# A change to a kernel

A Trainium2 kernel in raw Bass. Each change is traced through the code before it is run; then its result is given, and at the end why.

## The inputs

From the reference program:

~~~python
D_MODEL = 1024
BATCH = 1
SEQ = 256
DEPTH = 1
PLE_DIM = 256
EPS = 1e-6
SSD_HEADS = 16
SSD_HEAD_DIM = 64
SSD_INNER = SSD_HEADS * SSD_HEAD_DIM
SSD_GROUPS = 2
SSD_STATE = 64
SSD_CONV = 4
SSD_CHUNK = 128
SSD_CONV_CH = SSD_INNER + 2 * SSD_GROUPS * SSD_STATE
ATT_HEADS = 16
ATT_HEAD_DIM = 64
ATT_INNER = ATT_HEADS * ATT_HEAD_DIM
MOBA_BLOCK = 256
MOBA_TOPK = 3
MOBA_QCHUNK = 16
ROPE_THETA = 10000.0
IN_SPLITS = (SSD_INNER, SSD_CONV_CH, SSD_HEADS, ATT_INNER, ATT_INNER, ATT_INNER, D_MODEL, D_MODEL)
IN_WIDTH = 7440
N_GROUPS = 4
EXPERTS_PER_GROUP = 8
TOPK_IN_GROUP = 2
D_EXPERT = 256
HY_WIDTH = 512
HY_ORDER = 2
SHORT_CONV = 3
FILTER_EMB = 33
FILTER_HIDDEN = 64
DECAY_TARGET = 1e-2
FAST_DECAY = 0.3
SLOW_DECAY = 1.5
MIN_DECAY = math.log(DECAY_TARGET) / SLOW_DECAY
MAX_DECAY = math.log(DECAY_TARGET) / FAST_DECAY
MLA_HEADS = 8
QK_NOPE = 64
QK_ROPE = 32
QK_DIM = QK_NOPE + QK_ROPE
V_DIM = 64
Q_LORA = 384
KV_LORA = 256
ATTN_WIDTH = MLA_HEADS * V_DIM
def setup_inputs(seed=0):
    out = dict(first_inputs(seed))
    for name, value in second_inputs(seed + 1).items():
        if name != "x":
            out[name + "_2"] = value
    return out
def setup_inputs(seed=0):
    import zlib
    import numpy as np
    out = dict(_drawn_inputs(seed))
    spreads = {}
    factors = {'b_router_group': 8.0,
     'b_router_expert': 3.567,
     'ple_norm_w': 6.897,
     'g_norm_2': 8.0,
     'b_gate_2': 8.0,
     'b_short_2': 8.0,
     'b_f1_2': 8.0,
     'freq_1_2': 8.0,
     'b_f2_2': 8.0,
     'freq_2_2': 8.0,
     'hy_bias_2': 3.079,
     'g_cq_2': 64.0,
     'g_ckv_2': 64.0,
     'g_qn_2': 64.0,
     'g_kn_2': 64.0}
    for name, (base, spread) in spreads.items():
        noise = np.random.default_rng([zlib.crc32(name.encode()), seed]).standard_normal(out[name].shape)
        drawn = base * np.exp(spread * noise) if base else spread * noise
        out[name] = __import__('jax').numpy.asarray(drawn.astype(out[name].dtype))
    for name, factor in factors.items():
        out[name] = (out[name] * factor).astype(out[name].dtype)
    return out
~~~

## The kernel

This version passes the check below. Parts that the changes do not touch are left out, as marked.

~~~python
import math
from collections import deque
from contextlib import ExitStack, nullcontext
import numpy as np
import concourse.bass as bass
from concourse import mybir
F32 = mybir.dt.float32
F32R = mybir.dt.float32r
I32 = mybir.dt.int32
U32 = mybir.dt.uint32
ALU = mybir.AluOpType
ACT = mybir.ActivationFunctionType
AX = mybir.AxisListType
L = 256
D = 1024
# ... lines 16 to 20 left out
CAP = 32
# ... lines 22 to 33 left out
def constants():
# ... lines 35 to 41 left out
    one["iota"] = np.tile(np.arange(float(CAP)), (128, 1))
    half = np.arange(32, dtype=np.float32)
# ... lines 44 to 60 left out
    lo, hi = math.log(1e-2) / 1.5, math.log(1e-2) / 0.3
# ... lines 62 to 77 left out
        self.sem, self.n, self.value, self.passed = sem, 0, {}, {}
    def mark(self, *events, by=1):
        self.n += by
        for event in events:
            self.value[event] = self.n
        return by
    def after(self, e, event):
        return 1 if isinstance(e, Counting) else self.value[event]
    def wait_ge(self, e, *events):
        if isinstance(e, Counting):
            return
        v = max([self.value[event] for event in events], default=self.n)
        if self.passed.get(e.engine, 0) < v:
            self.passed[e.engine] = v
            e.wait_ge(self.sem, v)
# ... lines 93 to 104 left out
class Ring:
    def __init__(self, e, banks, where):
        self.e, self.banks, self.where = e, banks, where
        self.of, self.i, self.held = range(8), 0, {}
    def take(self, name, drainer, at=None):
        if at is None:
            at = self.of[self.i % len(self.of)]
            self.i += 1
        if at in self.held:
            signal, event = self.held[at]
            signal.wait_ge(self.e, event)
        self.held[at] = (drainer, name)
        self.where[name] = at
        return self.banks[at]
# ... lines 119 to 126 left out
def program(nc, A, out):
    ctx = ExitStack()
    with ctx:
        signal = lambda name: Signal(ctx.enter_context(nc.semaphore(name)))
        sb = lambda name, shape, dt=F32: ctx.enter_context(nc.sbuf_tensor(name, shape, dt))
        mm, ac, ve, po = signal("s_mm"), signal("s_ac"), signal("s_ve"), signal("s_po")
        hi, lo = signal("s_hi"), signal("s_lo")
# ... lines 134 to 153 left out
        X = sb("X", [128, 2, D])
        c1 = sb("c1", [128, sum(n for _, n in CONSTS + CONSTS1)])
        C = {}
# ... lines 157 to 173 left out
        where = {}
        pb = lambda name: banks[where[name]]
        banks_fb = lambda i: banks[where["fallback"][i]]
        ident = C["ident"]
        anw, mnw, snw, gw, sums = (sm(8) for _ in range(5))
# ... lines 179 to 192 left out
        mark = spos[0]
        ang, rn, rr, cosv, sinv = (sm(2, 32) for _ in range(5))
        dt, e1, u1, m1, dA, d1, r1 = (sm(2, 16) for _ in range(7))
# ... lines 196 to 199 left out
        lg = sm(2, 36)
        mark, spos[0] = spos[0], mark
# ... lines 202 to 207 left out
        cs, flag = sm(16), sm(1, dt=I32)
        rg, rg_turned, rf2 = sm(2), sm(2), sm(2)
        most, any_ = sm(1), sm(1)
        hs8 = [sm(2, 8), sm(2, 8)]
        mh8, nhq = sm(2, 8), sm(2, 8)
        wr = sb("wr", [128, 8, 36])
        WR = tuple(x[:, 0:288].rearrange("p (c n) -> p c n", c=8) for x in HD_)
# ... lines 215 to 230 left out
        OT, MT = (tuple(arena_r[:, o:o + 2048].rearrange("p (c l) -> p c l", c=8) for o in (hi_at, 0))
# ... lines 232 to 237 left out
        iota, hyb = C["iota"], rt_[0:1, 1024:2048]
        XNh, XNl = (x.rearrange("p c l -> p (c l)").rearrange("p (t d) -> p t d", t=2) for x in HT)
        lgT = sg_[0:36, 0:256]
        XG = [x.rearrange("p (c e) -> p c e", c=8) for x in (X.rearrange("p t d -> p (t d)"), arena[:, 6144:8192])]
        P = [cv_r[:, o:o + 512].rearrange("p (t e l) -> p t e l", t=2, e=8) for o in (0, 512)]
# ... lines 243 to 246 left out
        sel, slot, over = (HDf[1][:, o:o + 64].rearrange("p (t e) -> p t e", t=2) for o in (1088, 1152, 1216))
# ... lines 248 to 279 left out
        KK = arena[:, 15168:16704].rearrange("p (t d) -> p t d", t=2)
# ... lines 281 to 304 left out
        w_in, wso, wao, wo, w2, wpl, wpg, wuq, wukv, whn, wa2, wo2 = (m2(n) for n in (
# ... lines 306 to 309 left out
        tiles, chunk_at, last_in = [], {}, {}
# ... lines 311 to 350 left out
        ring, buffer_of, held_before, held_last = deque(), {}, {}, {}
# ... lines 352 to 374 left out
        def tile_parts(k):
            c, n = tiles[k]["shape"]
            return tuple(x[:, tiles[k]["slot"], 0:c * n].rearrange("p (c n) -> p c n", c=c) for x in (WH, WL))
        def tile_flat(k):
            c, n = tiles[k]["shape"]
            s = tiles[k]["slot"]
# ... lines 381 to 391 left out
                    before = tiles[self.k]["before"]
# ... lines 393 to 416 left out
        def tensor(e):
            ring = Ring(e, banks, where)
            todo = Steps()
            def mul(o, l, r, start=True, stop=True):
                return e.matmul(o, l, r, start=start, stop=stop, skip_group_check=True)
            def mul3(o, l, r, start, stop):
                mul(o, l[0], r[0], start, False)
                mul(o, l[1], r[0], False, False)
                return mul(o, l[0], r[1], False, stop)
            def turn(o, i):
                k = i.shape[0]
                return e.transpose(o, i, ident[0:k, 0:k])
            def gemm_chunk(name, key, c, o, lhs, ready, turned=False):
                k, j, last = chunk_at[key][c]
# ... lines 431 to 450 left out
            def channels(key, names, n, ready, drainers, within=None):
                o = [ring.take(name, by) for name, by in zip(names, drainers)]
                for c in range(8):
                    k, j, last = chunk_at[key][c]
                    lo.wait_ge(e, k)
# ... lines 456 to 468 left out
            def transposed(name, src, kc, turned=False, rows="(p c)", ready=None):
                for j in range(0, kc, 2):
# ... lines 471 to 480 left out
                    ins.then_inc(mm.sem, mm.mark((name, "T", j)))
# ... lines 482 to 488 left out
            turn(ring.take("colp", ve)[:, 0:114], rows[0:114, :]).then_inc(mm.sem, mm.mark("colp"))
# ... lines 490 to 496 left out
            turn(o[:, 16:32], dtT[:, 128:256]).then_inc(mm.sem, mm.mark("dt"))
# ... lines 498 to 508 left out
            turn(o[:, 0:128], XBC[:, 8, 0:128]).then_inc(mm.sem, mm.mark("bn"))
# ... lines 510 to 514 left out
            mul(o[:, 32:48], one, dA[:, 0, :]).then_inc(mm.sem, mm.mark("cum"))
            gemm(("v", 0), ("v", 0), HT, "n1", (ve, ac), [where[("xs", t, 0)] for t in range(2)])
            for n, src in (("q", Q), ("k", K)):
                ve.wait_ge(e, (n, 0), (n, 1))
                for j0 in range(0, 8, 2):
# ... lines 520 to 524 left out
                    ins.then_inc(mm.sem, mm.mark((n + "T", j0)))
# ... lines 526 to 535 left out
            for g, by in enumerate((ve, ac)):
                o = ring.take(("pv", g), by)
                mul(o[:, :], BN, XE[:, g * 512:g * 512 + 512]).then_inc(mm.sem, mm.mark(("pv", g)))
# ... lines 539 to 558 left out
            def values(h):
# ... lines 560 to 567 left out
                mul(held_o[1][:, hc:hc + 64], pv[:, 256:384], V[:, 1, h * 64:h * 64 + 64], False, True).then_inc(
# ... lines 569 to 590 left out
            def attended_T(js):
                for j in js:
# ... lines 593 to 598 left out
                    ins.then_inc(mm.sem, mm.mark(("oT", "T", j)))
            def states(t, g):
# ... lines 601 to 605 left out
                if t == 1:
# ... lines 607 to 609 left out
                    mul(o[:, :], XBC[g * 64:g * 64 + 64, 9, 128:256], PV[g * 64:g * 64 + 64, :]).then_inc(
                        mm.sem, mm.mark(("yi", g)))
            def halves_T(name, src, half, ready):
                ve.wait_ge(e, ready)
                for j in (4 * half, 4 * half + 2):
                    o = ring.take((name, "T", j), ve)
                    for c in (j, j + 1):
                        for t in range(2):
                            o_ = (c - j) * 256 + t * 128
                            ins = turn(o[:, o_:o_ + 128], src[:, t, c * 128:c * 128 + 128])
                    ins.then_inc(mm.sem, mm.mark((name, "T", j)))
            ring.of, ring.i = range(6), 0
# ... lines 622 to 633 left out
            ring.of = range(8)
# ... lines 635 to 638 left out
            gemm(("wso", 0), ("wso", 0), HT, "yT", (ve, ve))
            def gemm_around(key, lhs, ready, at, between):
                o = [ring.take((key, t), ve) for t in range(2)]
                for c in range(8):
                    gemm_chunk(key, key, c, o, lhs, ready)
                    if c == at:
# ... lines 645 to 661 stand in the diff
            ring.of, ring.i = [i for i in [*apart, where["lg"]] if i not in acc], 0
            o = ring.take("lgT", ve)
            ac.wait_ge(e, "lg")
            for t in range(2):
                ins = turn(o[:, t * 36:t * 36 + 36], lgT[:, t * 128:t * 128 + 128])
            ins.then_inc(mm.sem, mm.mark("lgT"))
            for i in range(4):
                mul(held_acc[i][:, :], ident, X[:, i // 2, 512 * (i % 2):512 * (i % 2) + 512], True, False).then_inc(
                    mm.sem, mm.mark("x acc"))
            o = ring.take("rank", ve)
            ve.wait_ge(e, "sel")
            mul(o[:, 0:32], C["tri"], sel[:, 0, :])
# ... lines 674 to 691 stand in the diff
                o = ring.take(("pt", q), ve)
                for t in range(2):
                    turn(o[:, t * 128:t * 128 + 128], pv[t])
                ve.wait_ge(e, "comb")
                for t in range(2):
                    ins = mul(o[:, 256:260], pv[t], comb[:, t, 4 * q:4 * q + 4], t == 0, t == 1)
# ... lines 698 to 700 left out
                i = buffer_of[name]
                d_expert[i].wait_ge(e, name)
                return held[i].rearrange("p (c n) -> p c n", c=chunks)
            def first(q, m):
# ... lines 705 to 714 stand in the diff
                                  held_tile((m, q, g), 8)[:, c, :], c == 0, c == 7)
                ins.then_inc(mm.sem, mm.mark((m, q)))
            def hidden_T(q):
                o = ring.take(("hid", q), ve)
                ve.wait_ge(e, ("gu", q))
                for c in range(2):
                    ins = turn(o[:, c * 128:c * 128 + 128], HG[q % 2][:, c:c + 255:2])
                ins.then_inc(mm.sem, mm.mark(("hid", q)))
            def down(q):
                o = [ring.take(("yb", q, h), ve, at=yb[h]) for h in range(2)]
                ve.wait_ge(e, ("hid", q))
                for h in range(2):
                    for c in range(2):
                        for g in range(4):
                            ins = mul(o[h][CAP * g:CAP * g + CAP, :], HGT[q % 2][:, c, CAP * g:CAP * g + CAP],
                                      held_tile(("down", q, g), 2)[:, c, 512 * h:512 * h + 512], c == 0, c == 1)
                    ins.then_inc(mm.sem, mm.mark(("down", q, h), *([("down", q)] if h else [])))
            def scatter(q):
                ve.wait_ge(e, ("pt", q))
                for h in range(2):
                    ve.wait_ge(e, ("yb", q, h))
                    for t in range(2):
                        for y in (YH, YL):
                            ins = mul(held_acc[2 * t + h][:, :], PTt[q % 4][:, t * 128:t * 128 + 128],
                                      y[:, 512 * h:512 * h + 512], False, q == 7 and y is YL)
                    ins.then_inc(mm.sem, mm.mark(("sc", q, h)))
            def filter_layer(n, wgt, src):
                o = ring.take(("fh", n), ve)
                mul(o[0:64, 0:256], wgt, src).then_inc(mm.sem, mm.mark(("fh", n)))
# ... lines 744 to 771 left out
            def overflow():
                where["fallback"] = tuple(ring.of)
                fb = [banks[i] for i in ring.of]
                ve.wait_ge(e, "flag")
                with e.If(e.value_load(flag[0:1, :], min_val=0, max_val=1) > 0):
                    e.wait_ge(ac.sem, ac.after(e, ("px", 1, 1)))
                    e.wait_ge(ve.sem, ve.after(e, ("px", 1, 0)))
                    for c in range(8):
                        if c >= 2:
                            e.wait_ge(fac.sem, fac.after(e, ("T", c - 2)))
                        for i, x in enumerate(XNs):
                            for t in range(2):
                                ins = turn(fb[c % 2][:, i * 256 + t * 128:i * 256 + t * 128 + 128],
                                           x[:, t, slice(c, c + 127 * 8 + 1, 8)])
                        ins.then_inc(fmm.sem, fmm.mark(("T", c)))
                    e.wait_ge(fac.sem, fac.after(e, ("T", 7)))
                    for x in range(32):
# ... lines 789 to 791 left out
                        for j in range(2):
                            for f in range(2):
                                for c in range(8):
                                    for p_ in range(2):
                                        ins = mul(fb[j][:, 256 * f:256 * f + 256], FGU[j][:, c, f:f + 255:2],
# ... lines 797 to 799 left out
                        for t in range(2):
                            for h in range(2):
                                for c in range(2):
                                    ins = mul(fb[h][:, :], FHID[:, c, t * 128:t * 128 + 128],
                                              FD[:, c, 512 * h:512 * h + 512], c == 0, c == 1)
                            ins.then_inc(fmm.sem, fmm.mark(("down", x, t)))
# ... lines 806 to 818 stand in the diff
                slots(q)
# ... lines 820 to 825 stand in the diff
                if q == 1:
                    d_late.wait_ge(e, "in")
                    o = ring.take("col2", ve)
                    turn(o[0:64, 0:4], rows2[:, :])
                    turn(o[:, 4:22], rows3[:, :]).then_inc(mm.sem, mm.mark("col2"))
# ... lines 831 to 842 left out
                if q == 1:
                    d_c2.wait_ge(e, "in")
                    d_filt.wait_ge(e, "in")
                    filter_layer(0, f1[:, :], C["zT"][0:33, :])
# ... lines 847 to 864 left out
            def gate_rows(t, chunks):
                for c in chunks:
                    k, j, last = chunk_at[("wpg", 1)][c]
                    lo.wait_ge(e, k)
# ... lines 869 to 873 left out
            def rows_of(j, t):
# ... lines 875 to 878 left out
                if t:
                    ins.then_inc(mm.sem, mm.mark(("ng", "T", j)))
# ... lines 881 to 1039 left out
        def scalar(e):
# ... lines 1041 to 1046 left out
                    if tiles[k]["before"] is not None:
                        mm.wait_ge(e, ("tile", tiles[k]["before"]))
                    elif k >= dense_again:
                        i = held_split + 2 * emptied.index(tiles[k]["slot"])
# ... lines 1051 to 1058 left out
            def high(name, dst, kc, w=None, after=None, first=0):
                if after:
                    mm.wait_ge(e, after)
                for j in range(first, kc, 2):
                    m = min(2, kc - j)
                    mm.wait_ge(e, (name, "T", j))
                    h_ = dst[0][:, j:j + m, :]
                    ps = pb((name, "T", j))[:, 0:m * 256].rearrange("p (c l) -> p c l", c=m)
                    if w is None:
                        e.activation(h_, ps, ACT.Copy).then_inc(ac.sem, ac.mark((name, "hi", j)))
# ... lines 1069 to 1072 left out
            def drain(name, dst, f, n=512, by=None):
                for t in range(2):
                    mm.wait_ge(e, (name, t))
                    scale = 1.0 if by is None else by[:, t:t + 1]
                    e.activation(dst[:, t, :], pb((name, t))[:, 0:n], f, scale=scale).then_inc(ac.sem, ac.mark((name, t)))
            def drain_t(name, dst):
                mm.wait_ge(e, name)
                e.activation(dst, pb(name)[:, 0:dst.shape[1]], ACT.Copy).then_inc(ac.sem, ac.mark(name))
            def filled(name, c):
# ... lines 1082 to 1086 left out
                if name == ("z", 0):
                    drain(name, Z[:, :, 0:512], ACT.Copy)
                elif name == ("z", 1):
                    drain(name, Z[:, :, 512:1024], ACT.Copy)
                elif name[0] == "g":
                    mm.wait_ge(e, ("s", 15))
                    drain(name, (GS, GA)[i // 2][:, :, 512 * (i % 2):512 * (i % 2) + 512], ACT.Copy)
                elif name == "cq":
                    ve.wait_ge(e, ("ks", 7), "rg")
                    drain(name, CQ, ACT.Copy, 384, rg)
                elif name == "ck":
                    ve.wait_ge(e, ("z", 1))
                    drain(name, CK, ACT.Copy, 288, rg)
# ... lines 1100 to 1133 left out
            for i, gs in enumerate(((0, 1, 2, 3), (4, 5, 6, 7), (9, 8))):
                weights(chunk_at[("cx", i)][0][0] + 1)
                weights(used(("cx", i)))
                if i == 2:
                    mm.wait_ge(e, "dtT")
                    e.activation(dtT, pb("dtT")[0:16, 0:256], ACT.Copy).then_inc(ac.sem, ac.mark("dtT"))
# ... lines 1140 to 1150 left out
            ve.wait_ge(e, "e1")
            e.activation(e1, e1, ACT.Exp).then_inc(ac.sem, ac.mark("e1"))
# ... lines 1153 to 1166 left out
            for n, dst in (("qT", QT), ("kT", KT)):
                for j0 in (2, 6):
                    mm.wait_ge(e, (n, j0))
                    e.activation(dst[:, j0:j0 + 2, :], pb((n, j0))[:, :].rearrange("p (j l) -> p j l", j=2),
                                 ACT.Copy).then_inc(ac.sem, ac.mark((n, j0)))
# ... lines 1172 to 1176 left out
            e.activation(CB[:, 1:4:2, :], pb(("cb", 1))[:, 0:256].rearrange("p (i l) -> p i l", i=2),
                         ACT.Copy).then_inc(ac.sem, ac.mark(("cb", 1)))
            mm.wait_ge(e, ("pv", 1))
            e.activation(PV[64:128, :], pb(("pv", 1))[64:128, :], ACT.Copy).then_inc(ac.sem, ac.mark(("pv", 1)))
            weights(used(("v", 1)))
            d_wr.wait_ge(e, "in")
            e.activation(WR[0][:, :, :], wr[:, :, :], ACT.Copy).then_inc(ac.sem, ac.mark("wr"))
# ... lines 1184 to 1205 left out
            for k in range(5):
# ... lines 1207 to 1215 left out
                if k in (1, 2):
                    high("oT", OT, 4 * k, after=("pv1", 15), first=4 * k - 4)
# ... lines 1218 to 1233 left out
            high("yT", HT, 8, snw, after=(("g", 3), 1))
# ... lines 1235 to 1237 left out
            high("mT", MT, 4, after=(("wao", 1), 1))
            weights(used(("wso", 1)))
            high("mT", MT, 8, first=4)
            weights(used_before(("wo", 0), 4))
# ... lines 1242 to 1248 stand in the diff
            mm.wait_ge(e, "lg")
            e.activation(lgT, pb("lg")[0:36, 0:256], ACT.Copy).then_inc(ac.sem, ac.mark("lg"))
            po.wait_ge(e, ("rs", "nm"))
            for t in range(2):
                e.activation(XNh[:, t, :], X[:, t, :], ACT.Copy, scale=ss[:, t:t + 1]).then_inc(
                    ac.sem, ac.mark(("xh", t), "xh"))
# ... lines 1255 to 1257 left out
                    ac.sem, ac.mark("ge"))
            ve.wait_ge(e, "w1")
            e.activation(w1[:, :, 1:2], w1[:, :, 1:2], ACT.Exp).then_inc(ac.sem, ac.mark("w1"))
            def gather(q, j):
# ... lines 1262 to 1272 stand in the diff
                        e.wait_ge(fmm.sem, fmm.after(e, ("T", c)))
                        for i in range(2):
                            ins = e.activation(FT[i][:, c, :], banks_fb(c % 2)[:, i * 256:i * 256 + 256], ACT.Copy,
                                               scale=mnw[:, c:c + 1])
                        ins.then_inc(fac.sem, fac.mark(("T", c)))
# ... lines 1278 to 1287 left out
            def spectrum(c):
                _, _, o_, _ = SPECTRA[c]
                mm.wait_ge(e, ("ks", c - 1))
                e.activation((KI, KR)[c // 4][:, 0, o_ * 512:o_ * 512 + 512], pb(("ks", c - 1))[:, :], ACT.Copy).then_inc(
                    ac.sem, ac.mark(("ks", c - 1)))
# ... lines 1293 to 1298 stand in the diff
                if q == 0:
                    cst2, flat = A["cst2"], lambda n: A[n].rearrange("a k n -> (a k) n")
                    for cut in (slice(0, 1024), slice(2112, cst2.shape[1])):
# ... lines 1302 to 1309 left out
                if q == 7:
                    for i in range(2):
                        mm.wait_ge(e, ("px", i, 1))
                        e.activation(PX[1][:, 512 * i:512 * i + 512], pb(("px", i, 1))[:, :], ACT.Copy).then_inc(
# ... lines 1314 to 1317 left out
                for h in range(2):
                    mm.wait_ge(e, ("down", q, h))
                    sl = slice(512 * h, 512 * h + 512)
                    e.activation(YH[:, sl], pb(("yb", q, h))[:, :], ACT.Copy, scale=cs[:, q:q + 1]).then_inc(
# ... lines 1322 to 1325 left out
                if q == 1:
                    mm.wait_ge(e, "pT")
                    e.activation(PT_, pb("pT")[:, :].rearrange("p (c l) -> p c l", c=2), ACT.Copy).then_inc(
# ... lines 1329 to 1333 left out
            for i in range(2):
                mm.wait_ge(e, ("sc", 7, i))
                e.activation(X[:, 0, 512 * i:512 * i + 512], pb(("acc", i))[:, :], ACT.Copy).then_inc(
# ... lines 1337 to 1340 left out
            e.activation(XN[:, 0, :], X[:, 0, :], ACT.Square, accum_out=ss[:, 0:1]).then_inc(ac.sem, ac.mark(("sq", "np")))
# ... lines 1342 to 1345 left out
            def gate(i, t):
# ... lines 1347 to 1349 left out
                e.activation(SG[:, t, :], pb((("wpg", i), t))[:, :], ACT.Sigmoid, scale=ss[:, t:t + 1]).then_inc(
# ... lines 1351 to 1375 left out
            def conv_T(i):
                mm.wait_ge(e, ("u", i, 1))
                e.activation(U[:, 1, i, :], pb(("u", i, 1))[:, :], ACT.Copy).then_inc(ac.sem, ac.mark(("u", i, 1)))
# ... lines 1379 to 1383 left out
            mm.wait_ge(e, ("ng", "T", 6))
            for t in range(2):
                e.activation(X[:, t, :], XN[:, t, :], ACT.Copy, scale=norm_of["nf"][:, t:t + 1]).then_inc(
# ... lines 1387 to 1421 left out
            for i in range(2):
# ... lines 1423 to 1425 left out
                e.activation(h8(KK[:, 1, 384 * i:384 * i + 384], 96)[:, :, 0:64], ps[:, :, 0:64], ACT.Copy).then_inc(
                    ac.sem, ac.mark(("kk", i)))
                e.activation(h8(V2[:, 1, 256 * i:256 * i + 256], 64), ps[:, :, 64:128], ACT.Copy).then_inc(
                    ac.sem, ac.mark((("kv", i), 1)))
            mm.wait_ge(e, ("ckT", "T", 0))
# ... lines 1431 to 1456 left out
            def heads(h):
# ... lines 1458 to 1464 left out
                e.activation(KH[:, s, :], pb(("hd", h))[0:96, 256:512], ACT.Copy).then_inc(ac.sem, ac.mark(("hd", h)))
# ... lines 1466 to 1495 left out
        def vector(e):
# ... lines 1497 to 1643 left out
            e.scalar_tensor_tensor(out=e1, in0=m1, scalar=-2.0, in1=dt, op0=ALU.mult, op1=ALU.add).then_inc(
                ve.sem, own("e1"))
            ac.wait_ge(e, "e1")
            e.tensor_scalar(u1, e1, 1.0, None, ALU.add).then_inc(ve.sem, own("u1"))
# ... lines 1648 to 1695 left out
            ac.wait_ge(e, "wr")
            e.tensor_tensor(WR[1][:, :, :], wr[:, :, :], WR[0][:, :, :].bitcast(F32), ALU.subtract).then_inc(
                ve.sem, own("wr"))
# ... lines 1699 to 1711 left out
            def divided(h):
                ac.wait_ge(e, ("e", h))
                for t in range(2):
# ... lines 1715 to 1718 left out
                    e.tensor_tensor(hd(O[:, t, (h - 7) * 64:(h + 1) * 64]), hd(pb(("o", h // 8, t))[:, :]),
                                    rs.unsqueeze(2).to_broadcast([128, 8, 64]), ALU.mult).then_inc(
# ... lines 1721 to 1799 left out
            for i in range(2):
# ... lines 1801 to 1808 left out
                if i == 0:
                    low("yT", HT, 8, snw)
            for i in range(2):
                for t in range(2):
                    cut = slice(512 * i, 512 * i + 512)
# ... lines 1814 to 1820 left out
                if i == 0:
                    weights(used(("wso", 0)))
                    weights(used_before(("wso", 1), 4))
                    low("mT", MT, 4)
            low("mT", MT, 8, first=4)
            weights(used(("wso", 1)))
            weights(used_before(("wo", 0), 4))
            def residual(name, i, event):
                for t in range(2):
# ... lines 1830 to 1836 stand in the diff
            residual(("wo", 1), 1, ("x mix", 1))
            ve.wait_ge(e, ("x mix", 1))
            e.memset(g8, -3.0e38).then_inc(ve.sem, own("g8"))
            norm_sum("nm", X, cv_[:, :])
            low("nm", HT, 8, mnc, first=4)
            rnm = norm_of["nm"]
            def gather_low(t):
                ac.wait_ge(e, ("xh", t))
                e.scalar_tensor_tensor(out=XNl[:, t, :], in0=X[:, t, :], scalar=rnm[:, t:t + 1],
                                       in1=XNh[:, t, :].bitcast(F32), op0=ALU.mult, op1=ALU.subtract).then_inc(
                    ve.sem, ve.mark(("xl", t)))
            po.wait_ge(e, ("rs", "nm"))
# ... lines 1849 to 1854 left out
            for t in range(2):
                e.scalar_tensor_tensor(out=lg[:, t, 4:36], in0=pb("lgT")[:, t * 36 + 4:t * 36 + 36],
                                       scalar=rnm[:, t:t + 1], in1=rb[:, 4:36], op0=ALU.mult, op1=ALU.add).then_inc(
                    ve.sem, ve.mark("lgT", "lg"))
# ... lines 1859 to 1867 left out
            e.tensor_tensor(goh, iota[:, 0:4].unsqueeze(1).to_broadcast([128, 2, 4]),
                            gf[:, :, 0:1].to_broadcast([128, 2, 4]), ALU.is_equal).then_inc(ve.sem, own("goh"))
            ve.wait_ge(e, "goh", "lg")
# ... lines 1871 to 1873 left out
            e.tensor_tensor(by_group(es), by_group(lg[:, :, 4:36]), chosen, ALU.mult).then_inc(ve.sem, own("es"))
# ... lines 1875 to 1887 left out
            for i, o_ in enumerate((o1, o2)):
                e.tensor_tensor(o_, iota[:, 0:8].unsqueeze(1).to_broadcast([128, 2, 8]),
                                ef[:, :, i:i + 1].to_broadcast([128, 2, 8]), ALU.is_equal).then_inc(ve.sem, own("o12"))
            ve.wait_ge(e, "o12")
            e.tensor_tensor(e8, o1, o2, ALU.add).then_inc(ve.sem, own("both"))
            ve.wait_ge(e, "both")
            e.tensor_tensor(by_group(sel), chosen, in_group(e8), ALU.mult).then_inc(ve.sem, own("sel"))
            e.tensor_tensor(ge, g8[:, :, 0:4], gm[:, :, 0:1].to_broadcast([128, 2, 4]), ALU.subtract).then_inc(
                ve.sem, own("ge"))
            e.tensor_tensor(w1[:, :, 1:2], em[:, :, 1:2], em[:, :, 0:1], ALU.subtract).then_inc(ve.sem, own("w1"))
            gather_low(0)
            mm.wait_ge(e, "rank")
            e.tensor_tensor(sel, pb("rank")[:, 0:64].rearrange("p (t e) -> p t e", t=2), sel, ALU.mult).then_inc(
# ... lines 1901 to 1916 stand in the diff
                kv = KF[t][:, i * 512:i * 512 + 512]
                mm.wait_ge(e, ("kf", n))
                d_c2.wait_ge(e, "in")
                e.tensor_tensor(kv, pb(("kf", n))[:, :], C["decay"][:, t * 512:t * 512 + 512], ALU.mult).then_inc(
                    ve.sem, ve.mark(("kf", n)))
                if t == 0 and i % 2 == 0:
                    d_hyb.wait_ge(e, "in")
                    ve.wait_ge(e, ("kf", n))
# ... lines 1925 to 1932 stand in the diff
            ac.wait_ge(e, "ge", "w1")
            e.reciprocal(gs_, gs_).then_inc(ve.sem, own("gs"))
            e.tensor_scalar(w1[:, :, 0:1], w1[:, :, 1:2], 1.0, None, ALU.add).then_inc(ve.sem, own("w1b"))
# ... lines 1936 to 1940 left out
            e.tensor_tensor(w1, w1, gs_.unsqueeze(2).to_broadcast([128, 2, 2]), ALU.mult).then_inc(ve.sem, own("w1e"))
            ve.wait_ge(e, "w1e")
            for i, o_ in enumerate((o1, o2)):
                e.tensor_tensor(o_, o_, w1[:, :, i:i + 1].to_broadcast([128, 2, 8]), ALU.mult).then_inc(
                    ve.sem, own("o12b"))
            ve.wait_ge(e, "o12b")
# ... lines 1947 to 1961 stand in the diff
                    for x in range(32):
                        e.wait_ge(fac.sem, fac.after(e, x))
                        e.tensor_tensor(FHID, FSU, banks_fb(1)[:, :].rearrange("p (f l) -> p f l", f=2), ALU.mult).then_inc(
                            fve.sem, fve.mark(("hid", x)))
                        for t in range(2):
                            e.wait_ge(fmm.sem, fmm.after(e, ("down", x, t)))
                            for h in range(2):
                                av = pb(("acc", 2 * t + h))[:, :]
                                part = sg_[:, 0:512]
                                e.tensor_scalar(part, banks_fb(h)[:, :], over[:, t, x:x + 1], None, ALU.mult).then_inc(
# ... lines 1972 to 1977 left out
                            ins.then_inc(fve.sem, fve.mark(("x", x) if t else ("half", x)))
# ... lines 1979 to 1992 left out
            for q in range(8):
# ... lines 1994 to 1997 left out
                for g in range(4):
                    e.tensor_copy(cs[CAP * g:CAP * g + CAP, q:q + 1],
                                  pb(("pt", q))[CAP * g:CAP * g + CAP, 256 + g:257 + g])
                e.tensor_copy(PTt[q % 4], pb(("pt", q))[:, 0:256]).then_inc(ve.sem, ve.mark(("pt", q)))
# ... lines 2002 to 2007 stand in the diff
                if q in (1, 3):
                    ranks(q // 2 + 2)
                if q == 1:
# ... lines 2011 to 2028 left out
                for h in range(2):
                    sl = slice(512 * h, 512 * h + 512)
                    ac.wait_ge(e, ("yh", q, h))
                    e.scalar_tensor_tensor(out=YL[:, sl], in0=pb(("yb", q, h))[:, :], scalar=cs[:, q:q + 1],
                                           in1=YH[:, sl].bitcast(F32), op0=ALU.mult, op1=ALU.subtract).then_inc(
                        ve.sem, ve.mark(("yb", q, h)))
# ... lines 2035 to 2049 left out
            for i in range(2):
                mm.wait_ge(e, ("sc", 7, i))
                e.tensor_copy(X[:, 1, 512 * i:512 * i + 512], pb(("acc", 2 + i))[:, :]).then_inc(
# ... lines 2053 to 2059 left out
            def gated(i, t):
# ... lines 2061 to 2065 left out
                e.tensor_tensor(X[:, t, cut], X[:, t, cut], SG[:, t, :], ALU.add).then_inc(
# ... lines 2067 to 2078 left out
            for t in range(2):
                e.tensor_tensor(XN[:, t, :], X[:, t, :], fw, ALU.mult).then_inc(ve.sem, ve.mark(("z", t)))
# ... lines 2081 to 2171 left out
            for t in range(2):
                e.tensor_copy(h8(KK[:, t, :], 96)[:, :, 64:96],
                              CK[:, t, 256:288].unsqueeze(1).to_broadcast([128, 8, 32])).then_inc(ve.sem, own("kr"))
            e.memset(mh8, -0.5).then_inc(ve.sem, own("mh8"))
            def head_sums():
                for i in range(2):
                    hsv = hs8[i].rearrange("p t h -> p (t h)")
                    ac.wait_ge(e, ("sqs", i))
                    e.tensor_reduce(hsv, sq.rearrange("p t (h d) -> p (t h) d", d=96), AX.X, ALU.add).then_inc(
# ... lines 2181 to 2189 left out
            def key_norm():
                sv = KK.rearrange("p t (h d) -> p (t h) d", d=96)
# ... lines 2192 to 2453 left out
~~~

## The check

Each version is built for the chip and then run in the instruction-level simulator with its race detector on. The run must end, and the outputs must be finite and agree with the reference within bounds. A version can fail by a data race, a semaphore race, a deadlock, NaN or inf, wrong values, a read of memory that it has not written, or a refusal by the build. The simulator fills memory that was never written with NaN and refuses most reads of bytes that still belong to an earlier tile.

## Change 1, to the kernel above

~~~diff
--- before.py
+++ after.py
@@ -645,17 +645,47 @@
                         between()
             gemm_around(("wso", 1), HT, "yT", 4, lambda: halves_T("mT", MG, 0, ("mg", 0)))
             gemm_around(("wo", 0), MT, "mT", 2, lambda: halves_T("mT", MG, 1, ("mg", 1)))
-            gemm_around(("wo", 1), MT, "mT", 4, lambda: halves_T("nm", X, 0, ("x mix", 0)))
-            o = ring.take("lg", ac)
-            ve.wait_ge(e, "wr")
-            for half in range(2):
+            def last_product():
+                o = [ring.take((("wo", 1), t), ve) for t in range(2)]
+                for t in range(2):
+                    for c in range(8):
+                        k, j, last = chunk_at[("wo", 1)][c]
+                        lo.wait_ge(e, k)
+                        ve.wait_ge(e, ("mT", c))
+                        w = tuple(x[:, j, :] for x in tile_parts(k))
+                        ins = mul3(o[t][:, :], tuple(x[:, c, t * 128:t * 128 + 128] for x in MT), w, c == 0, c == 7)
+                        if c == 7 or t and last:
+                            ins.then_inc(mm.sem, mm.mark(*([(("wo", 1), t)] if c == 7 else []),
+                                                         *([("tile", k)] if t and last else [])))
+                        if (t, c) == (0, 4):
+                            halves_T("nm", X, 0, ("x mix", 0))
+                        if (t, c) == (1, 3):
+                            router(0)
+                        if (t, c) == (1, 6):
+                            right_T(0)
+            def router(half):
+                if half == 0:
+                    ring.take("lg", ac)
+                    ve.wait_ge(e, "wr")
                 for c in range(4 * half, 4 * half + 4):
                     ve.wait_ge(e, ("nm", c))
-                    ins = mul3(o[0:36, 0:256], tuple(x[:, c, :] for x in WR), tuple(x[:, c, :] for x in HT), c == 0,
+                    ins = mul3(pb("lg")[0:36, 0:256], tuple(x[:, c, :] for x in WR), tuple(x[:, c, :] for x in HT), c == 0,
                                c == 7)
-                if half == 0:
-                    halves_T("nm", X, 1, ("x mix", 1))
-            ins.then_inc(mm.sem, mm.mark("lg"))
+                if half:
+                    ins.then_inc(mm.sem, mm.mark("lg"))
+            def right_T(t):
+                ve.wait_ge(e, ("x mix", 1, t))
+                for j in (4, 6):
+                    if t == 0:
+                        ring.take(("nm", "T", j), ve)
+                    for c in (j, j + 1):
+                        o_ = (c - j) * 256 + t * 128
+                        ins = turn(pb(("nm", "T", j))[:, o_:o_ + 128], X[:, t, c * 128:c * 128 + 128])
+                    if t:
+                        ins.then_inc(mm.sem, mm.mark(("nm", "T", j)))
+            last_product()
+            right_T(1)
+            router(1)
             acc = [where[("nm", "T", j)] for j in (0, 2, 4, 6)]
             held_acc = [ring.take(("acc", i), (ac, ac, ve, ve)[i], at=acc[i]) for i in range(4)]
             apart = [(where["lg"] + i) % 8 for i in range(1, 8)]
@@ -674,18 +704,30 @@
             mul(o[:, 32:64], one, sel[:, 0, :], True, False)
             mul(o[:, 32:64], C["tri"], sel[:, 1, :], False, True).then_inc(mm.sem, mm.mark("rank"))
             def gather(q, j):
+                first_e = 0 if q else 4
+                n = 256 - 32 * first_e
                 o = ring.take(("xg", q, j), ve)
                 ve.wait_ge(e, ("P", q))
-                ve.wait_ge(e, ("xl", 0))
-                ve.wait_ge(e, ("xl", 1))
-                ac.wait_ge(e, "xh")
                 for c in (2 * j, 2 * j + 1):
                     for t in range(2):
                         for x in (XNh, XNl):
-                            ins = mul(o[:, (c % 2) * 256:(c % 2) * 256 + 256], x[:, t, slice(c, c + 127 * 8 + 1, 8)],
-                                      P[q % 2][:, t, :, :].rearrange("p e l -> p (e l)"), t == 0 and x is XNh,
+                            ins = mul(o[:, (c % 2) * 256:(c % 2) * 256 + n], x[:, t, slice(c, c + 127 * 8 + 1, 8)],
+                                      P[q % 2][:, t, first_e:, :].rearrange("p e l -> p (e l)"), t == 0 and x is XNh,
                                       t == 1 and x is XNl)
                 ins.then_inc(mm.sem, mm.mark(("xg", q, j)))
+            def gather_first():
+                o = [ring.take(("xb", i), (ac, ve)[i]) for i in range(2)]
+                ac.wait_ge(e, "xh")
+                ve.wait_ge(e, ("P", "first"))
+                for x, t in ((XNh, 0), (XNh, 1), (XNl, 0), (XNl, 1)):
+                    if x is XNl:
+                        ve.wait_ge(e, ("xl", t))
+                    for c in range(8):
+                        ins = mul(o[c // 4][:, (c % 4) * 128:(c % 4) * 128 + 128], x[:, t, slice(c, c + 127 * 8 + 1, 8)],
+                                  P[0][:, t, 0:4, :].rearrange("p e l -> p (e l)"), x is XNh and t == 0 and c % 4 == 0,
+                                  x is XNl and t == 1)
+                        if x is XNl and t and c % 4 == 3:
+                            ins.then_inc(mm.sem, mm.mark(("xb", c // 4)))
             def slots(q):
                 pv = [P[q // 2 % 2].bitcast(F32)[:, t, 4 * (q % 2):4 * (q % 2) + 4, :].rearrange("p e l -> p (e l)")
                       for t in range(2)]
@@ -705,10 +747,12 @@
                 if m == "gate":
                     held_gu[:] = [ring.take(("gu", q), ve)]
                 o_ = 256 * (m == "up")
-                for j in range(4):
+                for j in range(4 if q else 0):
                     ac.wait_ge(e, ("xg", q // 2, j))
                     ve.wait_ge(e, ("xg", q // 2, j))
                 for c in range(8):
+                    if q == 0:
+                        (ac, ve)[c // 4].wait_ge(e, ("xf", c))
                     for g in range(4):
                         l = (4 * (q % 2) + g) * CAP
                         ins = mul(held_gu[0][CAP * g:CAP * g + CAP, o_:o_ + 256], XG[q // 2 % 2][:, c, l:l + CAP],
@@ -806,13 +850,9 @@
                             if t == 0:
                                 e.wait_ge(fve.sem, fve.after(e, ("half", x)))
                     e.wait_ge(fve.sem, fve.after(e, ("x", 31)))
-            for j in range(4):
-                gather(0, j)
-            o = ring.take("over", ve)
-            ve.wait_ge(e, "any")
-            mul(o[0:1, 0:1], any_, C["ones"][:, 0:1]).then_inc(mm.sem, mm.mark("over"))
-            yb = [ring.of[(ring.i + i) % 4] for i in range(2)]
-            ring.of, ring.i = [ring.of[(ring.i + i) % 4] for i in (2, 3)], 0
+            gather_first()
+            yb = [where[("xb", i)] for i in range(2)]
+            ring.of, ring.i = [i for i in ring.of if i not in yb], 0
             for q in range(8):
                 first(q, "gate")
                 first(q, "up")
@@ -820,6 +860,12 @@
                 if q:
                     scatter(q - 1)
                 hidden_T(q)
+                if q == 0:
+                    for j in range(4):
+                        gather(0, j)
+                    o = ring.take("over", ve)
+                    ve.wait_ge(e, "any")
+                    mul(o[0:1, 0:1], any_, C["ones"][:, 0:1]).then_inc(mm.sem, mm.mark("over"))
                 if q < 6:
                     gather(q // 2 + 1, 2 * (q % 2))
                     gather(q // 2 + 1, 2 * (q % 2) + 1)
@@ -1242,7 +1288,7 @@
             high("nm", HT, 4, mnc, after=(("wso", 1), 1))
             weights(used(("wo", 1)))
             mm.wait_ge(e, ("yT", "T", 6))
-            ve.wait_ge(e, ("x mix", 1))
+            ve.wait_ge(e, ("x mix", 1, 0))
             ss = norm_of["nm"]
             e.activation(sg_[:, :], X[:, 0, :], ACT.Square, accum_out=ss[:, 0:1]).then_inc(ac.sem, ac.mark(("sq", "nm")))
             high("nm", HT, 8, mnc, first=4)
@@ -1262,11 +1308,13 @@
                 mm.wait_ge(e, ("xg", q, j))
                 if q >= 2:
                     mm.wait_ge(e, ("up", 2 * q - 3))
-                c = 2 * j
-                e.activation(XG[q % 2][:, c, :], pb(("xg", q, j))[:, 0:256], ACT.Copy, scale=mnw[:, c:c + 1]).then_inc(
+                c, l = 2 * j, 0 if q else 128
+                e.activation(XG[q % 2][:, c, l:], pb(("xg", q, j))[:, 0:256 - l], ACT.Copy, scale=mnw[:, c:c + 1]).then_inc(
                     ac.sem, ac.mark(("xg", q, j)))
-            for j in range(4):
-                gather(0, j)
+            mm.wait_ge(e, ("xb", 0))
+            for c in range(4):
+                e.activation(XG[0][:, c, 0:128], pb(("xb", 0))[:, c * 128:c * 128 + 128], ACT.Copy,
+                             scale=mnw[:, c:c + 1]).then_inc(ac.sem, ac.mark(("xf", c), ("xb", 0)))
             def overflow():
                 with e.If(e.value_load(flag[0:1, :], min_val=0, max_val=1) > 0):
                     for c in range(8):
@@ -1293,6 +1341,9 @@
             for q in range(8):
                 mm.wait_ge(e, ("up", q))
                 e.activation(HG[q % 2], pb(("gu", q))[:, 0:256], ACT.Silu).then_inc(ac.sem, ac.mark(("su", q)))
+                if q == 0:
+                    for j in range(4):
+                        gather(0, j)
                 if q < 6:
                     gather(q // 2 + 1, 2 * (q % 2))
                     gather(q // 2 + 1, 2 * (q % 2) + 1)
@@ -1830,7 +1881,7 @@
                     cut = slice(512 * i, 512 * i + 512)
                     mm.wait_ge(e, (name, t))
                     e.tensor_tensor(X[:, t, cut], pb((name, t))[:, :], X[:, t, cut], ALU.add).then_inc(
-                        ve.sem, ve.mark((name, t), event))
+                        ve.sem, ve.mark((name, t), event, (*event, t)))
             residual(("wo", 0), 0, ("x mix", 0))
             weights(used(("wo", 0)))
             low("nm", HT, 4, mnc)
@@ -1901,16 +1952,17 @@
                 ve.sem, ve.mark("rank"))
             ve.wait_ge(e, "rank")
             e.tensor_scalar(slot, sel, 1.0, None, ALU.subtract).then_inc(ve.sem, own("slot"))
-            def ranks(q):
+            def ranks(q, e0=0, e1=8, event=None):
                 if q >= 2:
                     mm.wait_ge(e, ("xg", q - 2, 3), ("pt", 2 * q - 3))
-                sv = slot[:, :, 8 * q:8 * q + 8].unsqueeze(3).to_broadcast([128, 2, 8, CAP])
-                iv = iota.unsqueeze(1).unsqueeze(1).to_broadcast([128, 2, 8, CAP])
-                e.tensor_tensor(P[q % 2], sv, iv, ALU.is_equal).then_inc(ve.sem, ve.mark(("P", q)))
+                sv = slot[:, :, 8 * q + e0:8 * q + e1].unsqueeze(3).to_broadcast([128, 2, e1 - e0, CAP])
+                iv = iota.unsqueeze(1).unsqueeze(1).to_broadcast([128, 2, e1 - e0, CAP])
+                e.tensor_tensor(P[q % 2][:, :, e0:e1, :], sv, iv, ALU.is_equal).then_inc(
+                    ve.sem, ve.mark(event or ("P", q)))
             def gather(q, j):
-                c = 2 * j + 1
+                c, l = 2 * j + 1, 0 if q else 128
                 ac.wait_ge(e, ("xg", q, j))
-                e.tensor_scalar(XG[q % 2][:, c, :], pb(("xg", q, j))[:, 256:512], mnw[:, c:c + 1], None,
+                e.tensor_scalar(XG[q % 2][:, c, l:], pb(("xg", q, j))[:, 256:512 - l], mnw[:, c:c + 1], None,
                                 ALU.mult).then_inc(ve.sem, ve.mark(("xg", q, j)))
             def kernels(n):
                 t, i = n // 4, n % 4
@@ -1925,8 +1977,13 @@
                     e.tensor_tensor(kv[0:1, :], kv[0:1, :], hyb[:, i * 256:i * 256 + 512], ALU.add).then_inc(
                         ve.sem, ve.mark(("kh", n)))
             ve.wait_ge(e, "slot")
-            ranks(0)
+            ranks(0, 0, 4, ("P", "first"))
             gather_low(1)
+            mm.wait_ge(e, ("xb", 1))
+            for c in range(4, 8):
+                e.tensor_scalar(XG[0][:, c, 0:128], pb(("xb", 1))[:, c * 128 - 512:c * 128 - 384], mnw[:, c:c + 1], None,
+                                ALU.mult).then_inc(ve.sem, ve.mark(("xf", c), ("xb", 1)))
+            ranks(0, 4, 8)
             e.tensor_reduce(most, sel, AX.XY, ALU.max).then_inc(ve.sem, own("most"))
             ve.wait_ge(e, "most")
             e.tensor_scalar(any_, most, CAP + 0.5, None, ALU.is_gt).then_inc(ve.sem, own("any"))
@@ -1947,15 +2004,9 @@
             e.tensor_tensor(o1, o1, o2, ALU.add).then_inc(ve.sem, own("o1c"))
             ve.wait_ge(e, "o1c")
             e.tensor_tensor(by_group(comb), chosen, in_group(o1), ALU.mult).then_inc(ve.sem, own("comb"))
-            for j in range(4):
-                gather(0, j)
+            ranks(1)
             ve.wait_ge(e, "comb")
             e.scalar_tensor_tensor(out=over, in0=sel, scalar=CAP + 0.5, in1=comb, op0=ALU.is_gt, op1=ALU.mult)
-            mm.wait_ge(e, "over")
-            e.tensor_scalar(any_[0:1, :], pb("over")[0:1, 0:1], 1.0, None, ALU.min).then_inc(ve.sem, own("over"))
-            ve.wait_ge(e, "over")
-            e.tensor_copy(flag[0:1, :], any_[0:1, :]).then_inc(ve.sem, own("flag"))
-            ranks(1)
             def overflow():
                 with e.If(e.value_load(flag[0:1, :], min_val=0, max_val=1) > 0):
                     e.wait_ge(mm.sem, mm.after(e, ("sc", 6, 1)))
@@ -2002,6 +2053,13 @@
                 mm.wait_ge(e, ("hid", q))
                 e.tensor_copy(HGT[q % 2], pb(("hid", q))[:, 0:256].rearrange("p (c l) -> p c l", c=2)).then_inc(
                     ve.sem, ve.mark(("hid", q)))
+                if q == 0:
+                    for j in range(4):
+                        gather(0, j)
+                    mm.wait_ge(e, "over")
+                    e.tensor_scalar(any_[0:1, :], pb("over")[0:1, 0:1], 1.0, None, ALU.min).then_inc(ve.sem, own("over"))
+                    ve.wait_ge(e, "over")
+                    e.tensor_copy(flag[0:1, :], any_[0:1, :]).then_inc(ve.sem, own("flag"))
                 if q < 6:
                     gather(q // 2 + 1, 2 * (q % 2))
                     gather(q // 2 + 1, 2 * (q % 2) + 1)
~~~

### Trace

1. Hunks in order.
- PE `last_product`/`router`/`right_T`: ("wo",1) becomes t-outer; "lg" and the ("nm","T",4/6) banks are taken inside it; new event ("x mix",1,t).
- PE `gather`: q=0 covers experts 4..7 only, n=128; the xl and xh waits leave. New `gather_first` uses banks ("xb",0/1) and P[0][:,:,0:4].
- PE `first`: q=0 waits ("xf",c).
- PE: `yb` becomes the xb banks; gather(0,·) and "over" move into the q=0 trip.
- ACT: Square waits ("x mix",1,0); XG[0][:,0:4,0:128] filled from xb0; gather(0,·) moved into q=0.
- DVE: `residual` adds (*event,t); `ranks` takes an expert range; xb1 drains to XG[0][:,4:8,0:128]; `ranks(1)` comes earlier; gather(0,·), over and flag move into q=0.

2. Ring in `last_product`. Let ("wo",1,0) take bank b. The takes run: wo1 t1 = b+1, nmT0 = b+2, nmT2 = b+3, lg = b+4, nmT4 = b+5, nmT6 = b+6. Before, ("mg",1) transposes sat at b-2, b-1 and ("wo",0) at b-4, b-3. So lg lands on the bank of ("wo",0,0) and waits for ve ("wo",0,0); nmT4 waits ("wo",0,1); nmT6 waits ve ("mT","T",·) of mg1. All those precede ("x mix",0) or the mT waits on DVE, so no cycle. acc = b+2, b+3, b+5, b+6. `apart` starts at b+5: b+5, b+6, b+7, b, b+1, b+2, b+3. Without acc, plus lg, ring.of = [b+7, b, b+1, b+4]. Four banks, matching the earlier modulus 4.

3. Can PE and the weight ring deadlock? ("tile",k) marks of ("wo",1) now fire only in t=1, so all its tiles are live at once. ACT's `weights(used(("wo",1)))` follows `high("nm",HT,4)`, which waits ("nm","T",0), issued at (0,4) after `lo.wait_ge` of chunk 4. In the old order `gemm_around(..., 4, halves_T)` also issued it after chunk 4, so chunks 0..4 are split earlier. Chunks 5..7 need slots whose `before` tiles finished. The slot count is left out; a cycle arises only if a ("wo",1) tile's `before` is another ("wo",1) tile, which the printed lines do not show.

4. `router(0)` at (1,3) waits ve ("nm",0..3). DVE order: residual wo0, weights, `low("nm",HT,4)`, then residual wo1. `low` needs ACT ("nm","hi",0/2), which need mm marks from (0,4). No wait on t=1 marks is printed. `right_T(0)` at (1,6) waits ("x mix",1,0), which needs mm (("wo",1),0), marked at (0,7). `right_T(1)` needs (("wo",1),1), marked at (1,7), before it. The order is acyclic.

5. PSUM groups. lg accumulates c=0..7 in its own bank, start at c==0, with other banks' matmuls between; the Trainium skill's PSUM page limits the bit clearing to the bank written. Bank b+5 takes t=0 columns 0:128, 256:384 and later t=1 columns 128:256, 384:512; the mark comes only at t=1, and ACT `high(first=4)` waits on it. Transposes do not accumulate across each other. ACT Square reads X[:,0,:] after ("x mix",1,0); DVE then writes only X[:,1,512:]. Disjoint.

6. `gather_first` banks. lgT = b+7, rank = b, xb0 = b+1 (held: ve (("wo",1),1)), xb1 = b+4 (held: ac "lg"). Both waits are satisfiable. In each bank only c%4==0 of (XNh,0) has start=True. It clears the bank's bits on 128 partitions; c=1..3 overwrite clear columns; the three later passes add. That is the first idiom the PSUM page allows, with disjoint columns 128 wide. P[0][:,t,0:4,:] is 128 contiguous elements. Waits: xh, ("P","first"), ("xl",0), ("xl",1). DVE issues `ranks(0,0,4)`, `gather_low(1)`, then waits ("xb",1): no cycle. These waits on PE also cover every later `gather`, so the removed waits lose nothing.

7. XG[0] aliases X: chunk c is bytes of X[t=c//4]. ACT writes c=0..3 (X[:,0]) after mm ("xb",0), which follows PE waits on ("xl",0) and ("xl",1), so the DVE reads of X in `gather_low` are done; "x acc" matmuls precede on PE, and matmuls complete in order per the TensorE page. DVE writes c=4..7 after mm ("xb",1), which follows the xh and xl waits through PE; its own `gather_low(1)` read is thus ordered by semaphore. Columns for c=4: 0:128; c=7: 384:512. Correct.

8. ACT drains xb0, DVE drains xb1, separate banks. `down(0)` retakes them at=yb, waiting ac ("xb",0) and ve ("xb",1), whose values are the last marks. `first(0)` reads l = 0..96+32, inside 0:128, waiting ("xf",c) from the right engine.

9. Two-bank ring [b+7, b] in trip q=0, ring.i=0. gu0 = b+7 (waits lgT), pt0 = b (waits rank), hid0 = b+7 (waits gu0), xg00 = b (pt0), xg01 = b+7 (hid0), xg02, xg03, over = b+7... counting: takes 0..6 are gu, pt, hid, xg00..xg03, so xg03 = b+7 at index 6 and over = b at index 7 (waits xg02), xg10 = b+7 (xg03), xg11 = b (waits ve "over"). DVE order in q=0: pt0, hid0, gather(0,0..3), over, flag, gather(1,0), gather(1,1). Each PE wait points at an earlier DVE event. `ve.mark` for "over" is `own("over")`, as before. `slots(0)` waits "comb", which DVE now reaches without any PE wait past ("xb",1). `slots(0)`'s own P wait is left out; its data comes from ("P","first"), already waited. No deadlock.

10. gather(0,j) shapes. n=128; PE writes columns 0:128 and 256:384. ACT reads 0:128, DVE reads 256:384 after ACT's mark, both into XG[0][:,c,128:256]. P[0][:,t,4:,:] comes from `ranks(0,4,8)` under ("P",0). These writes are disjoint from the 0:128 that `first(0)` read. `first(1)` reads 128:256 after ("xg",0,j) from both engines. `slots(1)` reads experts 4..7, after PE's ("P",0) wait.

11. Removed waits. `ranks(1)` writes P[1] in cv_r with no wait, as q<2; it reads `slot`, waited earlier. It formerly followed the mm "over" wait. cv_ was written by `norm_sum` on DVE; `ranks(0)` sits after ve "slot" waits, and so does `ranks(1)`. Who else reads cv_r[512:1024] is left out; any PE reader precedes ("xb",1). The `over` instruction has no increment of its own; it is followed by later DVE marks and read only inside `overflow`. DVE rewrites any_[0:1] after mm "over", closing the PE read. The "any" that PE waits for in trip q=0 is marked by DVE before its own loop. `flag` is written in q=0; DVE waits "over" first; PE waits "flag" in `overflow`; ACT's wait is left out, and ACT's gather(1,·) waits order it behind DVE "over" but its waits on down/yb from trip q=1 on follow flag. `ranks(2)` at q=1 waits ("xg",0,3) and ("pt",1), covering all readers of P[0].

12. Weighing. No certain fault shows in the printed lines. The possible ones are a weight-slot cycle from holding all ("wo",1) tiles (step 3) and an unseen alias of P[1] (step 11). The riskiest new access is the XG[0] write over X, closed by `mm.wait_ge(e, ("xb", 0))` and `("xb", 1)` behind PE's xl and xh waits. The version is expected to pass.

Verdict before the run: it passes the check (chance of passing: 72 in 100).

### Result

The version passed the check.

## Why change 1 passed

A near version failed with a data race:

~~~text
PsumBankConflict: PSUM bank conflict (core 0): Activation READ(pb5) and the earlier PE WRITE(pb5) both use PSUM bank 5, partitions 0-31, and nothing orders them: the earlier instruction is PE instruction #1524 and engine Activation is only synchronized with PE instructions through #1522.
Prior Instruction I-1756 :  PE Matmult out=[dt.float32@pb5_set+384:[[512, 128], [1, 128]]] in=[dt.float32r@cv_o_set+256:[[1024, 128], [1, 128]], dt.float32r@HTl_set+1027:[[2048, 128], [8, 128]]] start_tensor_calc=False stop_tensor_calc=True tile_size=(128, 128) tile_position=(0, 0)  update:S[s_mm]++1
[cut]
~~~

From that version to this one (the hunks that bear on the fault; 2 others are left out):

~~~diff
--- before.py
+++ after.py
@@ -727,6 +727,6 @@
                                   P[0][:, t, 0:4, :].rearrange("p e l -> p (e l)"), x is XNh and t == 0 and c % 4 == 0,
                                   x is XNl and t == 1)
-                        if x is XNl and t and c % 2:
-                            ins.then_inc(mm.sem, mm.mark(("xf", c // 2)))
+                        if x is XNl and t and c % 4 == 3:
+                            ins.then_inc(mm.sem, mm.mark(("xb", c // 4)))
             def slots(q):
                 pv = [P[q // 2 % 2].bitcast(F32)[:, t, 4 * (q % 2):4 * (q % 2) + 4, :].rearrange("p e l -> p (e l)")
@@ -1312,8 +1312,8 @@
                 e.activation(XG[q % 2][:, c, l:], pb(("xg", q, j))[:, 0:256 - l], ACT.Copy, scale=mnw[:, c:c + 1]).then_inc(
                     ac.sem, ac.mark(("xg", q, j)))
-            for c in range(0, 8, 2):
-                mm.wait_ge(e, ("xf", c // 2))
-                e.activation(XG[0][:, c, 0:128], pb(("xb", c // 4))[:, (c % 4) * 128:(c % 4) * 128 + 128], ACT.Copy,
-                             scale=mnw[:, c:c + 1]).then_inc(ac.sem, ac.mark(("xf", c)))
+            mm.wait_ge(e, ("xb", 0))
+            for c in range(4):
+                e.activation(XG[0][:, c, 0:128], pb(("xb", 0))[:, c * 128:c * 128 + 128], ACT.Copy,
+                             scale=mnw[:, c:c + 1]).then_inc(ac.sem, ac.mark(("xf", c), ("xb", 0)))
             def overflow():
                 with e.If(e.value_load(flag[0:1, :], min_val=0, max_val=1) > 0):
@@ -1980,9 +1980,8 @@
             ranks(0, 0, 4, ("P", "first"))
             gather_low(1)
-            for c in range(1, 8, 2):
-                ac.wait_ge(e, ("xf", c - 1))
-                e.tensor_scalar(XG[0][:, c, 0:128], pb(("xb", c // 4))[:, (c % 4) * 128:(c % 4) * 128 + 128],
-                                mnw[:, c:c + 1], None, ALU.mult).then_inc(
-                    ve.sem, ve.mark(("xf", c), *([("xb", c // 4)] if c % 4 == 3 else [])))
+            mm.wait_ge(e, ("xb", 1))
+            for c in range(4, 8):
+                e.tensor_scalar(XG[0][:, c, 0:128], pb(("xb", 1))[:, c * 128 - 512:c * 128 - 384], mnw[:, c:c + 1], None,
+                                ALU.mult).then_inc(ve.sem, ve.mark(("xf", c), ("xb", 1)))
             ranks(0, 4, 8)
             e.tensor_reduce(most, sel, AX.XY, ALU.max).then_inc(ve.sem, own("most"))
~~~

The weakest place is the drain of the `gather_first` banks. The rule comes from the Trainium skill, "PSUM — Partial Sum Buffer": two engines on one bank and quadrant collide even on disjoint columns, so the guard goes by bank.

The near version marked `if x is XNl and t and c % 2`, so ScalarE's wait on `("xf", 0)` was met after c=1 of the last pass. The message fits this. The prior matmul I-1756 writes `pb5_set+384` from `HTl_set+1027`, which is 1024 for t=1 plus c=3. It is PE #1524, and ScalarE is ordered only through #1522, two earlier, which is c=1. The read is likely that of columns 0:128.

In the passing version `c % 4 == 3` puts the mark `("xb", c // 4)` on the last matmul into each bank. `mm.wait_ge(e, ("xb", 0))` and `mm.wait_ge(e, ("xb", 1))` stand before the first reads. While ScalarE reads bank 0 of the pair, PE writes c=4..7 into the other one.

Each bank also has one reader now. The near version alternated ScalarE and VectorE within a bank, which the same page counts as a collision when unordered; no run shows that pair. The pass is a simulator result; the chip is not run.

The trace in hindsight. Step 8 ("separate banks") and the waits of step 7 decided it, but no step checked that the mark sits on each bank's last matmul; step 12 ranked the write over X first.

Step 9 is false in "`slots(0)`'s own P wait is left out": `slots` is printed without a gap up to its transposes and has no P wait. Step 11 is too broad in "ACT's gather(1,·) waits order it behind DVE "over"": that holds from j=1 on (j=2 and j=3 come in trip q=1), but j=0 follows `("xg", 0, 3)`, marked before "over".

Steps 3, 4 and 11 rested on left-out lines (tile slots, `low`, readers of `cv_r`, ScalarE's flag ordering). The run settles the slot cycle and the P[1] alias in the simulator.

To carry over. When a change lets ScalarE or VectorE drain a PSUM bank that several matmuls fill in column pieces, check that the awaited increment sits on the last matmul into that bank or on a later matmul, not on the last one into the columns read. Check also that two readers of one bank are ordered against each other.
